# A change to a kernel

A Trainium2 kernel in raw Bass. Each change is traced through the code before it is run; then its result is given, and at the end why.

## The inputs

From the reference program:

~~~python
D_MODEL = 1024
BATCH = 1
SEQ = 1024
DEPTH = 1
DEC_BATCH = 8
DEC_SEQ = 4
PAST_LEN = 8192
PAGE_SIZE = 128
H_A = 4
HD_A = 128
D_A = H_A * HD_A
CONV_W = 4
GDN_CHUNK = 64
H_B = 4
DH_B = 64
D_B = H_B * DH_B
SGU_CHUNK = 128
H_C = 4
N_C = 64
D_C = H_C * N_C
RANK_W = 64
RANK_A = 64
RANK_G = 128
D_MIX = D_A + D_B + D_C
AB_SPLITS = (D_A, D_A, D_A, D_A, H_A, H_A, D_B, D_B)
C_SPLITS = (D_C, D_C, D_C, RANK_W, RANK_A, RANK_G)
C_OFF = sum(AB_SPLITS)
N_C_IN = sum(C_SPLITS)
N_IN = C_OFF + N_C_IN
N_GROUPS = 4
EXPERTS_PER_GROUP = 4
N_EXPERTS = N_GROUPS * EXPERTS_PER_GROUP
TOP_K_IN_GROUP = 2
D_FF_E = 512
NORM_EPS = 1e-6
LN_EPS = 1e-5
GN_EPS = 64e-5
kernel_name = "hymba_style_gdn_sgu_rwkv7_hmoe_step"
~~~

The reference program's inputs, by name, type and shape:

~~~text
x_prompt: float32 [1, 1024, 1024]
x_sample: float32 [8, 4, 1024]
state_gdn: float32 [1, 8, 4, 128, 128]
state_gdn_conv: float32 [1, 8, 3, 1536]
state_rwkv: float32 [1, 8, 4, 64, 64]
state_rwkv_shift: float32 [1, 8, 1024]
norm_mix: float32 [1, 1024]
norm_ffn: float32 [1, 1024]
norm_final: float32 [1024]
w_in: float32 [1, 1024, 3592]
gdn_conv_w: float32 [1, 4, 1536]
gdn_a_log: float32 [1, 4]
gdn_dt_bias: float32 [1, 4]
gdn_norm_w: float32 [1, 128]
sgu_ln_w: float32 [1, 256]
sgu_ln_b: float32 [1, 256]
sgu_w: float32 [1, 4, 128, 128]
sgu_b: float32 [1, 4, 128]
rwkv_mu: float32 [1, 1024]
rwkv_w0: float32 [1, 256]
rwkv_w_up: float32 [1, 64, 256]
rwkv_a0: float32 [1, 256]
rwkv_a_up: float32 [1, 64, 256]
rwkv_g_up: float32 [1, 128, 256]
rwkv_k_k: float32 [1, 256]
rwkv_k_a: float32 [1, 256]
rwkv_r_k: float32 [1, 4, 64]
rwkv_ln_w: float32 [1, 256]
rwkv_ln_b: float32 [1, 256]
w_out: float32 [1, 1024, 1024]
router_group_w: float32 [1, 1024, 4]
router_group_b: float32 [1, 4]
router_expert_w: float32 [1, 1024, 16]
router_expert_b: float32 [1, 16]
expert_w_gate: float32 [1, 16, 1024, 512]
expert_w_up: float32 [1, 16, 1024, 512]
expert_w_down: float32 [1, 16, 512, 1024]
~~~

## The kernel

This version passes the check below. Parts that the changes do not touch are left out, as marked.

~~~python
from contextlib import ExitStack
import math
import numpy as np
import concourse.bass as bass
from concourse import mybir
ds = bass.ds
F32 = mybir.dt.float32
U32 = mybir.dt.uint32
I32 = mybir.dt.int32
ALU = mybir.AluOpType
ACT = mybir.ActivationFunctionType
AX_X = mybir.AxisListType.X
P = 128
D = 1024
KD = D // P
SEQ = 1024
NT = SEQ // P
NB, TB = 8, 4
NS = NB * TB
NTOK = SEQ + NS
NEXT = NTOK + NB
TILES = NT + 1
# ... lines 23 to 122 left out
def build(nc, A, O, debug=None):
    with ExitStack() as root:
        root.enter_context(nc.allow_non_contiguous_dma(reason="small transposed parameters and state rows"))
        def sems(prefix, names):
            return Names(**{n: root.enter_context(nc.semaphore(prefix + n)) for n in names})
        s = Names(**{n: nc.alloc_semaphore(name="s_" + n) for n in SEMS})
        ps = root.enter_context(nc.psum_tensor("ps", [P, 8, 512], F32))
        C = Ctx(nc, root)
        m = Names()
        m.ident, m.ones, m.causal, m.blk64 = (C.sb(n, P, P) for n in ("ident", "ones", "causal", "blk64"))
# ... lines 133 to 146 left out
        Q = Ctx(nc, persist)
        qkv = Q.sb("qkv", P, 12, NTOK)
        zg = Q.sb("zg", P, 4, NTOK)
        ub = Q.sb("ub", P, 2, NTOK)
        cb = Q.sb("cb", P, 8, NTOK)
# ... lines 152 to 156 left out
        pre = [Q.sb(f"pre_{u}", P, 3 + SEQ + NB * (3 + TB)) for u in range(2)]
        kk = [pre[c][:, 0:NTOK] for c in range(2)]
# ... lines 159 to 169 left out
        hT = T.sb("hT", P, KD, NEXT)
        wbuf = [T.sb(f"w_in_{u}", P, KD, P) for u in range(2)]
        wg = T.sb("w_gate_cols", P, KD, 32)
# ... lines 173 to 185 left out
        at = {b: n for n, b in enumerate(order)}
# ... lines 187 to 191 left out
        stage = qkv[:].rearrange("p a n -> p (a n)")
        rowtab = stage[0:NROWS, 0:P]
        cs_in = stage[0:NB * 3, 640:640 + 3 * DA]
        hp_in = stage[0:NB, 2176:2176 + D]
        x = [stage[:, 3200 + i * D:3200 + (i + 1) * D] for i in range(NT)] + [zg[:, 1, 0:D]]
        junk = zg[:, 0, 0:D]
        dg = [bb[:, 0, u * P:u * P + P] for u in range(2)]
        sguw = lw[:, 0, 0:H * P].rearrange("p (h n) -> p h n", h=H)
        last_rows = lw[0:1 + NB, 1, 0:D]
        acc2 = zg[:, 2:4, :]
        acc = [acc2[:, u, :] for u in range(2)]
        sq, rs, dtmp, kc_part = acc[0], acc[1], lw[:, 0, :], zg[:, 1, :]
        XB = 3 + SEQ
        cbf, vbf = cb[:].rearrange("p a n -> p (a n)"), vbn[:].rearrange("p a n -> p (a n)")
# ... lines 206 to 215 left out
            return ps[:, 3 * u:3 * u + 3, :]
        p1.close()
# ... lines 218 to 224 stand in the diff
        with nc.Block() as block:
            @block.sync
# ... lines 227 to 286 left out
            def _(pe):
                def scaled_tile(i):
# ... lines 289 to 292 left out
                    for k in range(KD):
# ... lines 294 to 301 left out
                def chunk(b, c):
                    w, n = wbuf[weighted.index(b) % 2], CH if c < 2 else CH + NB
                    for k in range(KD):
                        last = pe.matmul(pbank(b)[:, c, 0:n], w[:, k, :], hT[:, k, c * CH:c * CH + n], start=(k == 0), stop=(k == KD - 1))
# ... lines 306 to 332 left out
                def mix(i):
# ... lines 334 to 344 left out
                    last.then_inc(s.mix, 1)
# ... lines 346 to 469 left out
            def _(act):
# ... lines 471 to 517 left out
                def norm(n):
                    if n >= 1:
                        act.wait_ge(s.nrm_done, n)
                    for c in range(3):
                        act.wait_ge(s.nrm, 3 * n + c + 1)
                        act.activation(rs[:, c * CH:c * CH + CH], ps[:, 6 + (n + c) % 2, 0:CH], ACT.Ln, bias=L2_EPS).then_inc(s.nrm_ln, 1)
                    act.drain()
                    act.activation(rs, rs, ACT.Exp, scale=-0.5).then_inc(s.rs, 1)
# ... lines 526 to 531 left out
                for j in range(12):
                    out_conv(j)
                    act.wait_ge(s.conv, j + 1)
                    act.activation(qkv[:, j, :], acc[j % 2], ACT.Silu).then_inc(s.silu, 1)
# ... lines 536 to 553 left out
                act.activation(cb[:, 7, :], cb[:, 7, :], ACT.Sigmoid).then_inc(s.drv, 1)
# ... lines 555 to 592 left out
                def out_z3(c):
                    act.wait_ge(s.zt, c + 1)
                    act.activation(zg[:, 3, c * CH:c * CH + CH], ps[:, (4, 5, 4)[c], 0:CH], ACT.Silu).then_inc(s.zte, 1)
                prompt.act_tiles(act, out_z3)
            @block.vector
            def _(dve):
# ... lines 599 to 613 left out
                def channels(i):
                    n, b = rows(i), 4 + 2 * (i % 2)
                    dve.wait_ge(s.xT, i + 1)
                    dve.tensor_tensor(hT[:, :, tokens(i):tokens(i) + n], ps[:, b:b + 2, :].rearrange("p a (k n) -> p (a k) n", n=P)[:, :, 0:n],
                                      bc(vec("norm_mix", 0, KD), 2, n), ALU.mult).then_inc(s.hT, 1)
# ... lines 619 to 630 left out
                def last_tokens(half):
                    dve.wait_ge(s.shT, half + 1)
                    dve.tensor_copy(last_rows[:, half * 512:half * 512 + 512], ps[0:1 + NB, 7, :]).then_inc(s.shc, 1)
# ... lines 634 to 663 left out
                def gate(i):
                    t0, k, n = batches[i]
                    dve.wait_ge(s.mix, i + 1)
# ... lines 667 to 739 left out
                for c in range(2):
                    dve.tensor_scalar(kk[c], cb[:, 2 + c, :], vec("rwkv_k_k", c), None, ALU.mult).then_inc(s.kr, 1)
# ... lines 742 to 750 left out
                for c in range(2):
                    dve.scalar_tensor_tensor(kc_part, bb[:, c, :], vec("rwkv_k_a", c), cb[:, 2 + c, :], ALU.mult, ALU.mult)
                    dve.drain()
                    dve.scalar_tensor_tensor(cb[:, 2 + c, :], cb[:, 2 + c, :], m.omka[:, c:c + 1], kc_part, ALU.mult, ALU.add).then_inc(s.kc, 1)
# ... lines 755 to 784 left out
        xy = F.sb("residual", P, TILES, D)
# ... lines 786 to 791 left out
        moe_sems = sems("e_", MOE_SEMS)
        output_stage(nc, A, O, sems("o_", TAIL_SEMS), early, moe_sems, ps, m, g, xy, route, h2_rows, sum_rows, gc_sample)
        experts(nc, A, moe_sems, ps, m, g, route, h2_rows, sum_rows)
        combine(nc, A, O, sems("f_", FIN_SEMS), g, sum_rows)
# ... lines 796 to 801 left out
def prompt_stage(st, nc, A, O, s, pr, z3, early, ps, m, g, gc_rows):
# ... lines 803 to 821 left out
    Z, Zp = sb("Z", P, 2, P), sb("Z_decayed", P, 2, P)
    (TA, TTA), (TC, TTC) = ((i[:, 0], i[:, 1]) for i in inv)
    sq, yb = XA, XC
    def cols(t):
        return slice(t * P, t * P + P)
# ... lines 827 to 840 left out
    flat = lambda a: a.rearrange("p h n -> p (h n)")
# ... lines 842 to 845 left out
    def pool_tiles(pool):
        def decays(e):
# ... lines 848 to 853 left out
            pool.tensor_tensor(ax[:], ac[:], g.lw[:, :, cols(e)], ALU.subtract).then_inc(s.aex, 1)
        def keys(e):
# ... lines 856 to 860 left out
            pool.tensor_tensor(KB[:, :, 0, :], g.cb[:, 2:4, cols(e)], e2[:], ALU.mult)
            pool.tensor_tensor(KB[:, :, 1, :], g.bb[:, :, cols(e)], e2[:], ALU.mult).then_inc(s.rkb, 1)
            if e >= 2:
                pool.wait_ge(s.y1, e - 1)
            for j in range(2):
                pool.tensor_tensor(KR[e % 2][:, j, 0, :], g.kk[j][:, cols(e)], ax[:, j, :], ALU.mult)
            pool.tensor_tensor(KR[e % 2][:, :, 1, :], g.cb[:, 0:2, cols(e)], ac[:], ALU.mult).then_inc(s.krk, 1)
# ... lines 868 to 881 left out
        for t in range(-1, NT):
            u, e = t + 1, t + 2
            if t == NT - 1:
                pool.memset(g.lw[:, :, 0:SEQ], 0.0).then_inc(early.zz, 1)
            if t >= 0:
# ... lines 887 to 889 left out
                pool.tensor_tensor(Zp[:], Z[:], el[:, :, t:t + 1].to_broadcast([P, 2, P]), ALU.mult).then_inc(s.zp, 1)
            if u < NT:
# ... lines 892 to 899 left out
                if t >= 0:
                    pool.wait_ge(s.ks, t + 1)
                else:
                    pool.wait_ge(pr.zt, 3)
                    pool.memset(S[:], 0.0)
                    pool.memset(Z[:], 0.0).then_inc(s.init, 1)
                pool.tensor_tensor(kd[:], g.qkv[:, 4:8, cols(u)], gq[u % 2][:], ALU.mult)
                pool.drain()
                pool.tensor_tensor(gq[u % 2][:], g.qkv[:, 0:4, cols(u)], gq[u % 2][:], ALU.mult).then_inc(s.kqd, 1)
            if t >= 0:
                pool.tensor_tensor(rk[:], g.cb[:, 0:2, cols(t)], g.cb[:, 2:4, cols(t)], ALU.mult)
# ... lines 911 to 914 left out
            if t >= 0:
                pool.wait_ge(s.og, t + 1)
                pool.wait_ge(s.rs, t + 1)
                pool.tensor_tensor(g.zg[:, :, cols(t)], g.zg[:, :, cols(t)], sq[:], ALU.mult).then_inc(s.odA, 1)
# ... lines 919 to 921 left out
            if t >= 0:
# ... lines 923 to 930 left out
                pool.drain()
                pool.tensor_tensor(g.cb[:, 6:8, cols(t)], g.cb[:, 6:8, cols(t)], yd[:], ALU.mult).then_inc(s.odC, 1)
# ... lines 933 to 938 stand in the diff
            now, nxt = t + 1, u + 1
            c = cols(u)
            if state:
                pe.wait_ge(s.kqd, now)
# ... lines 943 to 949 left out
                last.then_inc(s.ks, 1)
# ... lines 951 to 954 left out
                for j in range(2):
                    o = ps[:, 5, j * P:j * P + P]
                    pe.matmul(o, KR[t % 2][:, j, 0, :], Z[:, j, :], start=True, stop=False)
# ... lines 958 to 961 left out
            if prep:
# ... lines 963 to 965 left out
                for h in range(H):
                    pe.matmul(bank(6)[:, h, :], g.qkv[:, 4 + h, c], g.qkv[:, 4 + h, c], start=True, stop=True)
                    last = pe.matmul(bank(7)[:, h, :], g.qkv[:, 4 + h, c], g.qkv[:, h, c], start=True, stop=True)
# ... lines 969 to 983 left out
            if prep:
# ... lines 985 to 992 left out
                for j in range(2):
                    last = pe.transpose(ps[:, 1, j * P:j * P + P], g.cb[:, 4 + j, c], m.ident[:])
                last.then_inc(s.tokT, 1)
            if state:
# ... lines 997 to 1003 left out
                for j in range(2):
                    pe.matmul(ps[:, 5, 256 + j * P:256 + j * P + P], Z[:, j, :], KR[t % 2][:, j, 1, :], start=True, stop=False)
                    for x in range(2):
                        hp = slice(64 * x, 64 * x + 64)
# ... lines 1008 to 1011 left out
            def gram(y, b0):
                for h in range(H):
                    r = slice(64 * (h % 2), 64 * (h % 2) + 64)
# ... lines 1015 to 1046 left out
            def norm_sum():
                pe.wait_ge(s.sqo, now)
                pe.wait_ge(s.Sup, now)
                pe.matmul(ps[:, 4, :], m.ones[:], flat(sq[:]), start=True, stop=True).then_inc(s.osum, 1)
            def y_mean():
                pe.wait_ge(s.yc, now)
                pe.wait_ge(s.z, now)
                pe.matmul(ps[:, 5, 0:256], m.blk64[:], flat(yb[:]), start=True, stop=True).then_inc(s.ymu, 1)
            def bonus():
                pe.wait_ge(s.bon, now)
                pe.wait_ge(s.yd, now)
                pe.matmul(ps[:, 5, 256:512], m.blk64[:], flat(rk[:]), start=True, stop=True).then_inc(s.xb, 1)
            def y_var():
                pe.wait_ge(s.sqy, now)
# ... lines 1061 to 1070 stand in the diff
                last = pe.transpose(ps[:, 7, h * P:h * P + P], g.qkv[:, 8 + h, c], m.ident[:])
            last.then_inc(s.trv, 1)
# ... lines 1073 to 1105 left out
            for k in range(1, NLEV + 1):
# ... lines 1107 to 1125 left out
                if k == 2:
# ... lines 1127 to 1131 left out
                    for h in range(H):
                        last = pe.transpose(ps[:, 6, h * P:h * P + P], g.qkv[:, 4 + h, c], m.ident[:])
                    last.then_inc(s.trk, 1)
                pe.wait_ge(s.mA, w)
                (t_level(TTA, yx[0][k - 1], 0, k) if k < NLEV else t_top(TA, TTA, 0)).then_inc(s.UA, 1)
                pe.wait_ge(s.mC, w)
# ... lines 1138 to 1145 stand in the diff
            act.wait_ge(s.rkb, e)
        for j in range(2):
# ... lines 1148 to 1164 left out
    def act_tiles(act, out_z3):
        for t in range(-1, NT):
# ... lines 1167 to 1169 left out
            if state:
                act.wait_ge(s.xq, now)
                act.activation(flat(XC[:]), ps[:, 5, 0:256], ACT.Copy).then_inc(s.xc, 1)
# ... lines 1173 to 1177 left out
            if state:
                act.wait_ge(s.pp, now)
                act.activation(flat(PC[:]), ps[:, 5, 256:512], ACT.Copy, scale=-1.0).then_inc(s.pc, 1)
            if prep:
# ... lines 1182 to 1185 left out
                act.activation(flat(tokV[:]), ps[:, 1, 0:256], ACT.Copy).then_inc(s.tokc, 1)
            if not state:
                out_z3(0)
            if state:
                act.wait_ge(s.z, now)
                act.activation(flat(yb[:]), ps[:, 5, 256:512], ACT.Copy).then_inc(s.yc, 1)
# ... lines 1192 to 1205 left out
            if prep:
                act.wait_ge(s.trv, nxt)
# ... lines 1208 to 1211 left out
                act.activation(flat(TA), ps[:, 0, 0:256], ACT.Copy).then_inc(s.TA1, 1)
                act.wait_ge(s.fC, nxt)
                act.activation(flat(TC), ps[:, 2, 0:256], ACT.Copy).then_inc(s.TC1, 1)
            if state:
                act.wait_ge(s.osum, now)
                act.activation(flat(sq[:]), ps[:, 4, :], ACT.Ln, scale=1.0 / HA, bias=NORM_EPS)
# ... lines 1218 to 1221 left out
            if prep:
                act.wait_ge(s.trk, nxt)
# ... lines 1224 to 1226 left out
            if state:
# ... lines 1228 to 1230 left out
                act.activation(flat(sy[:]), ps[:, 5, 0:256], ACT.Ln, scale=1.0 / HC, bias=GN_EPS)
# ... lines 1232 to 1254 left out
    def dve_tiles(dve):
# ... lines 1256 to 1263 left out
        for t in range(-1, NT):
# ... lines 1265 to 1267 left out
            if state:
                dve.wait_ge(s.ks, now)
# ... lines 1270 to 1277 left out
                for j in range(2):
                    for x in range(2):
                        r = slice(64 * x, 64 * x + 64)
                        last = dve.scalar_tensor_tensor(Z[r, j, r], ps[r, 5, j * P + 64 * x:j * P + 64 * x + 64], el[r, j, t:t + 1],
                                                        Zp[r, j, r], ALU.mult, ALU.add)
# ... lines 1283 to 1296 left out
            if state:
                dve.wait_ge(s.sqo, now)
                dve.scalar_tensor_tensor(g.zg[:, :, cols(t)], bank(6), g.vec("gdn_norm_w"), g.zg[:, :, cols(t)], ALU.mult, ALU.mult).then_inc(s.og, 1)
# ... lines 1300 to 1310 left out
            def bonus_v():
                dve.wait_ge(s.xb, now)
                dve.tensor_tensor(rk[:], two(ps[:, 5, 256:512]), g.cb[:, 4:6, cols(t)], ALU.mult).then_inc(s.bv, 1)
# ... lines 1314 to 1322 left out
            for k in range(1, NLEV + 1):
# ... lines 1324 to 1340 left out
                    bonus_v()
                if k < NLEV:
# ... lines 1343 to 1349 stand in the diff
                sp.wait_ge(s.o, e - 1)
            if e == 1:
# ... lines 1352 to 1366 stand in the diff
        sp.dma_start(O["gdn_prompt"][0, 0].rearrange("h k v -> k h v"), S[:]).then_inc(s.out, 16)
        sp.wait_ge(s.fin, 1)
        for x in range(2):
            r = slice(64 * x, 64 * x + 64)
            sp.dma_start(O["rwkv_prompt"][0, 0].rearrange("(c x) v k -> x v c k", x=2)[x], Zp[r, :, r]).then_inc(s.out, 16)
# ... lines 1372 to 1374 left out
TAIL_SEMS = """zeros xo i4 gql mk mkc zt zc scan aex e123 krb krk eg kqd dtp dexp gA gAd kdc gC gCd tokc tt1 fl t1 yl ym wl tt2 X xq Xc xc vn pp vnew pc
o y on ysc yn oT bon yT sout tokm vm sc dS Sup dz zadd zdec zo zof st_out w x0 x1 wr wrn out x2 h2 h2p hT hTd h2o0 h2o1 lg lgd rs chosen tot rank
exd ex row slot id table once""".split()
def sample_views(g):
    S = [g.qkv[:, 8 + h, 0:SEQ].rearrange("p (b v) -> p b v", b=NB) for h in range(H)]
# ... lines 1380 to 1385 stand in the diff
def output_stage(nc, A, O, s, pre, moe_sems, ps, m, g, xy, route, h2_rows, sum_rows, gc_sample):
    wo = g.qkv[:, 0:KD, 0:D]
    S, zin, Z = sample_views(g)
    vm = g.bb[:, 0, 0:SEQ].rearrange("p (b v) -> p b v", b=NB)
# ... lines 1390 to 1396 stand in the diff
    where = lambda i: sm if order[i] == NT else slice(order[i] * P, order[i] * P + P)
    LAST = TILES - 1
    W = NG + NE
    with ExitStack() as st:
        T = Ctx(nc, st)
        ssq = T.sb("ffn_ssq", P, TILES, 2)
        wr = T.sb("w_router", P, KD, NG + NE)
# ... lines 1404 to 1430 left out
        wide = lambda a: g.cb[:, 3, a * P:a * P + P]
        kdec, Xs, vnew, on, sj = (wide(a) for a in range(5))
        gch, eg, egn = (wide(a).rearrange("p (h n) -> p h n", h=H) for a in range(5, 8))
        tok = g.cb[:, 2, 0:192].rearrange("p (x k) -> p x k", x=3)
        XC, PC, yc, yn = (g.cb[:, 2, 192 + a * HC:256 + a * HC] for a in range(4))
        LT, tl, TT1, T1, Ym, TT2, MR = (g.cb[:, 2, 448 + a * 64:512 + a * 64].rearrange("p (x n) -> p x n", x=2) for a in range(7))
        LB, at, atq, gct = (g.cb[:, 2, 896 + a * NS:928 + a * NS] for a in range(4))
# ... lines 1438 to 1444 left out
        q = [slice(NS * h, NS * h + NS) for h in range(H)]
        r = [slice(64 * (h % 2), 64 * (h % 2) + 64) for h in range(H)]
# ... lines 1447 to 1458 left out
        with nc.Block() as block:
            @block.sync
            def _(sp):
# ... lines 1462 to 1469 left out
                sp.dma_start(xy[:, 2:NT, :], A["x_prompt"][0, 2 * P:SEQ].rearrange("(t p) d -> p t d", p=P)).then_inc(s.x1, 16)
                sp.dma_start(xy[0:NS, NT, :], A["x_sample"].rearrange("b t d -> (b t) d")).then_inc(s.x1, 16)
# ... lines 1472 to 1488 left out
                for h in range(H):
                    for a in range(2):
# ... lines 1491 to 1497 stand in the diff
                sp.wait_ge(s.h2o0, 16 * ((TILES + 1) // 2))
                sp.wait_ge(s.h2o1, 16 * (TILES // 2))
                sp.wait_ge(s.xo, 16 * (TILES + 2))
            @block.gpsimd
            def _(pool):
# ... lines 1503 to 1510 left out
                pool.tensor_tensor(KB[:, :, 0, :], g.cb[:, 2:4, sm], e2[:], ALU.mult)
# ... lines 1512 to 1514 left out
                pool.tensor_tensor(KR[:, :, 1, :], g.cb[:, 0:2, sm], ac[:], ALU.mult)
# ... lines 1516 to 1521 left out
                pool.tensor_tensor(windows(kbm[:]), by_seq(g.qkv[:, 4:8, sm]), by_seq(egn), ALU.mult)
                pool.tensor_tensor(windows(qbm[:]), by_seq(g.qkv[:, 0:4, sm]), by_seq(eg), ALU.mult).then_inc(s.kqd, 1)
# ... lines 1524 to 1534 left out
                for h in range(H):
                    zz = Z[r[h], :, :, h // 2, r[h]]
                    last = pool.tensor_tensor(zz, zz, bc(el[r[h], h // 2, :].rearrange("p (q b) -> p q b", q=2), 3, HC), ALU.mult)
                last.then_inc(s.zdec, 1)
                pool.wait_ge(s.row, 1)
                for c in range(2):
                    of_c = slice(c * TILES, c * TILES + TILES)
                    pool.tensor_tensor(Aid[:, of_c], Arow[:, of_c], behind[:], ALU.mult).then_inc(s.id, 1)
            @block.tensor
# ... lines 1544 to 1550 stand in the diff
                    if ks[-1] == KD - 1:
                        last.then_inc(s.out, 1)
                def transposes(i, halves=(0, 1)):
                    n = rows(i)
                    if i == LAST:
                        pe.wait_ge(s.zof, 1)
                    elif i >= 1:
                        pe.wait_ge(s.hT, i)
                        pe.wait_ge(s.lgd, i)
                    for a in halves:
                        pe.wait_ge(s.x2, 2 * i + a + 1)
                        for k in range(4):
                            last = pe.transpose(xT_of(i, a)[:, k, 0:n], x_tile(i)[:, (4 * a + k) * P:(4 * a + k + 1) * P], m.ident[0:n, 0:n])
                    last.then_inc(s.h2p, 1)
                def router(i, halves=(0, 1)):
                    n, u = rows(i), i % 2
                    if i == 0:
                        pe.wait_ge(s.wrn, 1)
                    for a in halves:
                        if i == LAST and a == 1:
                            pe.wait_ge(s.hTd, 1)
                        else:
                            pe.wait_ge(s.hT, i + 1)
                        for k in range(4 * a, 4 * a + 4):
                            last = pe.matmul(ps[0:n, logit_bank(i), 0:W], h2T[u][:, k, 0:n], wr[:, k, :], start=(k == 0), stop=(k == KD - 1))
                    if halves[-1] == 1:
                        last.then_inc(s.lg, 1)
                def both(dst, w, cols, start=False, stop=False):
                    for c in range(2):
                        last = pe.matmul(dst, w, sel[:, c, cols].rearrange("p t e -> p (t e)"), start=start and c == 0, stop=stop and c == 1)
                    return last
                def ranks_first():
                    pe.wait_ge(s.chosen, 1)
                    n = (NT - 1) * NE
                    both(counts[:, 0:n], strict[:], slice(0, NT - 1), start=True)
                    pe.matmul(counts[:, 0:n], m.ones[:], before_t[:, 0:NT - 1].rearrange("p t e -> p (t e)"), start=False, stop=True)
                def ranks_last():
# ... lines 1588 to 1590 left out
                    both(totals, m.ones[:], slice(NT - 1, NT))
                    both(totals, m.ones[:], slice(NT, TILES), stop=True).then_inc(s.tot, 1)
                    both(counts[:, a:b], strict[:], slice(NT - 1, NT), start=True)
                    pe.matmul(counts[:, a:b], m.ones[:], before_t[:, NT - 1], start=False, stop=True)
                    both(counts[:, b:c], strict[:], slice(NT, TILES), start=True)
                    pe.matmul(counts[:, b:c], m.ones[:], before_t[:, NT - 1], start=False, stop=False)
                    both(counts[:, b:c], m.ones[:], slice(NT - 1, NT), stop=True).then_inc(s.rank, 1)
                def state_in():
                    pe.wait_ge(pre.z, 16 * 2 * H)
# ... lines 1600 to 1604 left out
                def masks_by_head():
# ... lines 1606 to 1613 left out
                    for a, src in enumerate((g.beta_all, g.gcum, g.kdf)):
# ... lines 1615 to 1617 left out
                def grams_a():
                    pe.wait_ge(s.zc, 2)
                    qk = g.qkv[:].rearrange("p (x h) n -> p h x n", x=3)
                    for h in range(H):
                        pe.matmul(ps[q[h], 5, 0:64].rearrange("p (x n) -> p x n", x=2), g.qkv[:, 4 + h, sm], qk[:, h, 0:2, sm], start=True, stop=True)
                    for h in range(H):
                        last = pe.matmul(ps[q[h], 5, 128:256], g.qkv[:, 4 + h, sm], m.ident[:], start=True, stop=True)
                    last.then_inc(s.gA, 1)
                def grams_c():
# ... lines 1627 to 1631 left out
                    for y in range(3):
                        for h in range(H):
                            src = KB[r[h], h // 2, y, :] if y < 2 else g.cb[r[h], 4 + h // 2, sm]
# ... lines 1635 to 1650 left out
                def residuals():
                    pe.wait_ge(s.kqd, 1)
                    pe.wait_ge(pre.s, 16 * H)
                    for h in range(H):
                        pe.matmul(ps[q[h], 7, 0:P], g.qkv[:, 8 + h, sm], m.ident[:], start=True, stop=False)
# ... lines 1656 to 1660 left out
                    for b in range(NB):
                        for h in range(H):
                            pe.matmul(ps[q[h], 6, 0:HC], krm[:, 0, h // 2, NS * b:NS * b + NS], Z[:, b // 4, b % 4, h // 2, r[h]], start=b == 0, stop=False)
# ... lines 1664 to 1676 left out
                def outputs():
# ... lines 1678 to 1686 left out
                    for b in range(NB):
                        for h in range(H):
                            pe.matmul(ps[q[h], 5, 0:HC], krm[:, 1, h // 2, NS * b:NS * b + NS], Z[:, b // 4, b % 4, h // 2, r[h]], start=b == 0, stop=False)
# ... lines 1690 to 1701 left out
                def gdn_state(half):
                    if half == 0:
# ... lines 1704 to 1708 left out
                    for h in range(H):
                        last = pe.matmul(ps[:, 4 + h, :], kdec[q[h], :], vm[q[h], 4 * half:4 * half + 4, :].rearrange("p b v -> p (b v)"), start=True, stop=True)
# ... lines 1711 to 1718 left out
                def state_out():
                    pe.wait_ge(s.zdec, 1)
                    for b in range(NB):
                        for j in range(2):
                            a = 2 * b + j
# ... lines 1724 to 1775 stand in the diff
                router(7)
                project(8, 1, range(4, KD))
                ranks_first()
                router(8, (0,))
                transposes(8, (1,))
                router(8, (1,))
# ... lines 1782 to 1791 left out
            def _(act):
                def norm(i):
                    n, u = rows(i), i % 2
                    act.wait_ge(s.x2, 2 * i + 2)
                    if i >= 2:
                        act.wait_ge((s.h2o0, s.h2o1)[u], 16 * (i // 2))
                    act.activation(h2[u][0:n, :], x_tile(i), ACT.Square, accum_out=ssq[0:n, i, 0:1])
                    act.drain()
                    act.activation(ssq[0:n, i, 1:2], ssq[0:n, i, 0:1], ACT.Ln, scale=1.0 / D, bias=NORM_EPS)
                    act.drain()
                    act.activation(ssq[0:n, i, 0:1], ssq[0:n, i, 1:2], ACT.Exp, scale=-0.5).then_inc(s.rs, 1)
                    act.drain()
                    act.activation(h2[u][0:n, :], x_tile(i), ACT.Copy, scale=ssq[0:n, i, 0:1]).then_inc(s.h2, 1)
                def to_channels(i):
                    n, u = rows(i), i % 2
                    act.wait_ge(s.h2p, i + 1)
                    if i >= 2:
                        act.wait_ge(s.lg, i - 1)
                    for a in range(1 if i == LAST else 2):
                        last = act.activation(h2T[u][:, 4 * a:4 * a + 4, 0:n], xT_of(i, a)[:, :, 0:n], ACT.Copy)
                    last.then_inc(s.hT, 1)
                act.wait_ge(s.zt, 1)
                for a in range(4):
                    act.activation(g.cb[:, 4 + a // 2, (a % 2) * 512:(a % 2) * 512 + 512], ps[:, 4 + a, :], ACT.Copy).then_inc(s.zc, 1)
# ... lines 1816 to 1830 left out
                norm(0)
                act.wait_ge(s.fl, 1)
                act.activation(T1.rearrange("p x n -> p (x n)"), ps[:, 4, 0:64], ACT.Copy).then_inc(s.t1, 1)
                to_channels(0)
                norm(1)
                to_channels(1)
                norm(2)
# ... lines 1838 to 1843 left out
                to_channels(2)
                norm(3)
# ... lines 1846 to 1861 left out
                to_channels(3)
                norm(4)
                to_channels(4)
# ... lines 1865 to 1876 stand in the diff
                for a, (t0, t1) in enumerate(parts):
                    act.wait_ge(s.exd, a + 1)
                    act.activation(route.exps[:, t0:t1], route.exps[:, t0:t1], ACT.Exp).then_inc(s.ex, 1)
            @block.vector
# ... lines 1881 to 1887 stand in the diff
                    n, t = rows(i), order[i]
                    dve.wait_ge(s.lg, i + 1)
# ... lines 1890 to 1894 left out
                for j in range(2):
                    last = dve.scalar_tensor_tensor(srk[:, j, :], g.cb[:, j, sm], g.vec("rwkv_r_k", j), g.cb[:, 2 + j, sm], ALU.mult, ALU.mult)
# ... lines 1897 to 1920 left out
                dve.tensor_tensor(behind[:], bc(ids[:], 2, ROWS_SLOT), bc(spare[:], 1, TILES), ALU.subtract)
                dve.drain()
# ... lines 1923 to 1928 stand in the diff
                dve.wait_ge(s.gql, 16 * (H + 1))
                dve.tensor_scalar(at, gct, GC, 0.0, ALU.subtract, ALU.min).then_inc(s.dtp, 1)
                dve.wait_ge(s.dexp, 1)
                dve.tensor_tensor(at, at, RW[:, NS:2 * NS], ALU.mult)
                dve.drain()
# ... lines 1934 to 1940 stand in the diff
                dve.tensor_tensor(LB, ps[:, 6, 96:128], RW[:, NS:2 * NS], ALU.mult).then_inc(s.gCd, 1)
                dve.drain()
# ... lines 1943 to 1974 stand in the diff
                dve.tensor_tensor(sbv[:], ps[:, 4, 256:256 + 2 * NS].rearrange("p (a n) -> p a n", a=2), g.cb[:, 4:6, sm], ALU.mult)
                for j in range(2):
                    dve.tensor_scalar(srk[:, j, :], ps[:, 5 + j, 256:256 + NS], g.vec("rwkv_ln_w", j), g.vec("rwkv_ln_b", j), ALU.mult, ALU.add)
                dve.drain()
# ... lines 1979 to 1985 stand in the diff
                    for h in range(H):
                        a = S[h][:, 4 * half:4 * half + 4, :]
# ... lines 1988 to 2004 stand in the diff
                    dve.drain()
                    return r
                el = L[:, :, NG:W].rearrange("p t (g e) -> p t e g", e=EPG)
# ... lines 2008 to 2028 left out
                def exponents(t0, t1):
                    dve.tensor_reduce(gmx[:, t0:t1], L[:, t0:t1, 0:NG], AX_X, ALU.max)
                    for c in range(2):
                        dve.tensor_tensor(by_place(sel2[:, c, t0:t1]), by_place(sel[:, c, t0:t1]), el[:, t0:t1], ALU.mult)
                    dve.drain()
# ... lines 2034 to 2042 stand in the diff
                step(dve.tensor_tensor, sels[:, 0:NT - 1], sel[:, 0, 0:NT - 1], sel[:, 1, 0:NT - 1], ALU.add)
                for t in range(NT - 1):
# ... lines 2045 to 2047 left out
                residual(8, 1)
# ... lines 2049 to 2073 left out
                for c in range(2):
                    of_c = slice(c * TILES, c * TILES + TILES)
# ... lines 2076 to 2090 left out
def expert_weight_buffers(g):
    flat, cbf, zgf = (b[:].rearrange("p a n -> p (a n)") for b in (g.qkv, g.cb, g.zg))
    wgu = [b[:, 0:2 * KD * FF].rearrange("p (x k f) -> p x k f", x=2, k=KD) for b in (flat, cbf)]
    wd = [b.rearrange("p (k d) -> p k d", d=D) for b in (flat[:, 2 * KD * FF:2 * KD * FF + FF * KD], zgf[:, 0:FF * KD])]
    return wgu, wd
def load_gate_up(sp, A, buf, e, sem):
    for x, name in enumerate(("expert_w_gate", "expert_w_up")):
        sp.dma_start(buf[:, x], A[name][0, e].rearrange("(k p) f -> p k f", p=P)).then_inc(sem, 16)
def third_gate_up(g):
    spans, k0 = [], 0
    for b, n in ((g.lw, 2), (g.bb, 2), (g.ub, 2), (g.kk[0], 1), (g.kk[1], 1)):
        f = b if n == 1 else b[:].rearrange("p a n -> p (a n)")
        spans.append((k0, n, f[:, 0:n * 2 * FF].rearrange("p (k x f) -> p k x f", x=2, f=FF)))
        k0 += n
    return spans
def load_third_gate_up(sp, A, spans, e, sem):
    for k0, n, buf in spans:
        for x, name in enumerate(("expert_w_gate", "expert_w_up")):
            sp.dma_start(buf[:, :, x], A[name][0, e, k0 * P:(k0 + n) * P, :].rearrange("(k p) f -> p k f", p=P)).then_inc(sem, 16)
def load_down(sp, A, buf, e, sem):
    sp.dma_start(buf, A["expert_w_down"][0, e].rearrange("(k p) d -> p k d", p=P)).then_inc(sem, 16)
def experts(nc, A, s, ps, m, g, route, h2_rows, sum_rows):
    with ExitStack() as st:
        T = Ctx(nc, st)
        QD, QF = D // 4, FF // 4
# ... lines 2116 to 2126 left out
        wd.append(T.sb("third_w_down", P, 4, D)[:])
        by_block = [[w[:, :, k] for k in range(KD)] for w in wgu] + [[buf[:, k] for _, n, buf in spans for k in range(n)]]
# ... lines 2129 to 2325 left out
def combine(nc, A, O, s, g, sum_rows):
    with ExitStack() as st:
        T = Ctx(nc, st)
        flat = g.qkv[:].rearrange("p a n -> p (a n)")
# ... lines 2330 to 2399 left out
~~~

## The check

Each version is built for the chip and then run in the instruction-level simulator with its race detector on. The run must end, and the outputs must be finite and agree with the reference within bounds. A version can fail by a data race, a semaphore race, a deadlock, NaN or inf, wrong values, a read of memory that it has not written, or a refusal by the build. The simulator fills memory that was never written with NaN and refuses most reads of bytes that still belong to an earlier tile.

## Change 1, to the kernel above

~~~diff
--- before.py
+++ after.py
@@ -218,7 +218,7 @@
         v_stack.close()
         g = Names(qkv=qkv, zg=zg, ub=ub, cb=cb, lw=lw, bb=bb, kk=kk, vec=vec, g_all=g_all, beta_all=beta_all,
                             gcum=gcum, kdf=kdf, gl_all=gl_all, glS=glS)
-        early = sems("pre_", "zz z s w".split())
+        early = sems("pre_", "zz z s w v out".split())
         prompt_sems = Names(**{n: nc.alloc_semaphore(name="tp_" + n) for n in PROMPT_SEMS})
         p2 = root.enter_context(ExitStack())
         prompt = prompt_stage(p2, nc, A, O, prompt_sems, s, at["z3"] + 1, early, ps, m, g, gc_rows)
@@ -933,6 +933,14 @@
             if e < NT:
                 masked(e)
     def pe_tiles(pe, columns_z3):
+        wo, mix = g.qkv[:, 0:KD, 0:D], mixed_rows(g)
+        def first_project(half, k0, k1):
+            if k0 == 0:
+                pe.wait_ge((early.w, early.v)[half], 16)
+            for k in range(k0, k1):
+                last = pe.matmul(ps[:, half, :], mix[k][:, cols(0)], wo[:, k, half * 512:half * 512 + 512], start=(k == 0), stop=(k == KD - 1))
+            if k1 == KD:
+                last.then_inc(early.out, 1)
         for t in range(-1, NT):
             u = t + 1
             state, prep = t >= 0, u < NT
@@ -1061,10 +1069,15 @@
                 pe.wait_ge(s.bv, now)
                 pe.matmul(ps[:, 5, 0:256], m.blk64[:], flat(sy[:]), start=True, stop=True).then_inc(s.yvar, 1)
             if not prep:
+                first_project(0, 0, 3)
                 norm_sum()
+                first_project(0, 3, 5)
                 y_mean()
+                first_project(0, 5, KD)
                 bonus()
+                first_project(1, 0, 2)
                 y_var()
+                first_project(1, 2, 4)
                 continue
             pe.wait_ge(s.atT, nxt)
             for h in range(H):
@@ -1138,8 +1151,9 @@
                 (t_level(TTC, yx[1][k - 1], 2, k) if k < NLEV else t_top(TC, TTC, 2)).then_inc(s.UC, 1)
         pe.wait_ge(s.z, NT)
         for j in range(2):
-            last = pe.transpose(ps[:, 0, j * P:j * P + P], Z[:, j, :], m.ident[:])
+            last = pe.transpose(ps[:, 7, j * P:j * P + P], Z[:, j, :], m.ident[:])
         last.then_inc(s.stT, 1)
+        first_project(1, 4, KD)
     def exps(act, e):
         act.wait_ge(s.aex, e + 1)
         if e >= 1:
@@ -1343,7 +1357,7 @@
                     dve.wait_ge(s.UC, w)
                     updates(1, 2, k).then_inc(s.uC, 1)
         dve.wait_ge(s.stT, 1)
-        dve.tensor_copy(flat(Zp[:]), ps[:, 0, 0:256]).then_inc(s.fin, 1)
+        dve.tensor_copy(flat(Zp[:]), ps[:, 7, 0:256]).then_inc(s.fin, 1)
     def sp_tiles(sp):
         for e in range(NT):
             if e >= 2:
@@ -1352,15 +1366,17 @@
                 sp.wait_ge(pr.zt, 3)
             sp.dma_start(gq[e % 2][:], gc_rows[e * H:e * H + H, :].partition_broadcast(P)).then_inc((s.gq0, s.gq1)[e % 2], 16)
         S_in, z_in, _ = sample_views(g)
+        sp.wait_ge(s.trv, NT)
+        sp.wait_ge(s.trk, NT)
+        sp.wait_ge(s.kqd, NT)
+        for half, sem in enumerate((early.w, early.v)):
+            c = slice(half * 512, half * 512 + 512)
+            sp.dma_start(g.qkv[:, 0:KD, c], A["w_out"][0, :, c].rearrange("(k p) d -> p k d", p=P)).then_inc(sem, 16)
         sp.wait_ge(early.zz, 1)
         for h in range(H):
             r = slice(64 * (h % 2), 64 * (h % 2) + 64)
             for q in range(2):
                 sp.dma_start(z_in[r, q, :, h // 2, r], A["state_rwkv"][0, 4 * q:4 * q + 4, h].rearrange("b v k -> v b k")).then_inc(early.z, 16)
-        sp.wait_ge(s.trv, NT)
-        sp.wait_ge(s.trk, NT)
-        sp.wait_ge(s.kqd, NT)
-        sp.dma_start(g.qkv[:, 0:KD, 0:D], A["w_out"][0].rearrange("(k p) d -> p k d", p=P)).then_inc(early.w, 16)
         for h in range(H):
             sp.dma_start(S_in[h], A["state_gdn"][0, :, h].rearrange("b k v -> k b v")).then_inc(early.s, 16)
         sp.wait_ge(s.Sup, NT)
@@ -1380,6 +1396,8 @@
     zin = g.lw[:, :, 0:SEQ].rearrange("p q (b c k) -> p q b c k", b=4, c=2)
     Z = g.cb[:, 4:6, 0:SEQ].rearrange("p q (b c k) -> p q b c k", b=4, c=2)
     return S, zin, Z
+def mixed_rows(g):
+    return [g.zg[:, k, :] for k in range(4)] + [g.ub[:, k, :] for k in range(2)] + [g.cb[:, 6 + k, :] for k in range(2)]
 def row_choice_views(g):
     n, ub, bb = 2 * TILES, *(b[:].rearrange("p a n -> p (a n)") for b in (g.ub, g.bb))
     return ub[:, 0:n * ROWS_SLOT].rearrange("p (a n) -> p a n", n=ROWS_SLOT), bb[:, 0:n * TABLE].rearrange("p (a n) -> p a n", n=TABLE)
@@ -1390,7 +1408,7 @@
     tokm = g.bb[:, 1, 0:SEQ].rearrange("p (x b v) -> p x b v", x=2, b=NB)
     h2T = [g.kk[u][:, 0:D].rearrange("p (k n) -> p k n", k=KD) for u in range(2)]
     h2 = [g.cb[:, u, 0:D] for u in range(2)]
-    mix = [g.zg[:, k, :] for k in range(4)] + [g.ub[:, k, :] for k in range(2)] + [g.cb[:, 6 + k, :] for k in range(2)]
+    mix = mixed_rows(g)
     sm = slice(SEQ, NTOK)
     order = list(range(NT - 1)) + [NT, NT - 1]
     rows = lambda i: P if order[i] < NT else NS
@@ -1491,7 +1509,7 @@
                         sp.dma_start(O["rwkv_sample"][0, 4 * a:4 * a + 4, h].rearrange("b v k -> v b k"), zin[r[h], a, :, h // 2, r[h]]).then_inc(s.st_out, 16)
                 out_rows(LAST)
                 wgu, wd = expert_weight_buffers(g)
-                sp.wait_ge(s.out, 2 * TILES)
+                sp.wait_ge(s.out, 2 * (TILES - 1))
                 load_gate_up(sp, A, wgu[0], 0, moe_sems.g0)
                 sp.wait_ge(s.st_out, 16 * 3 * H)
                 load_down(sp, A, wd[0], 0, moe_sems.d0)
@@ -1544,7 +1562,7 @@
             def _(pe):
                 def project(i, half, ks=range(KD)):
                     n = rows(i)
-                    if i >= 1 and ks[0] == 0:
+                    if ks[0] == 0:
                         pe.wait_ge(s.x2, 2 * (i - 1) + half + 1)
                     for k in ks:
                         last = pe.matmul(ps[0:n, half, :], mix[k][:, where(i)], wo[:, k, half * 512:half * 512 + 512], start=(k == 0), stop=(k == KD - 1))
@@ -1724,52 +1742,49 @@
                             last = pe.transpose(ps[:, 4 + a // 4, (a % 4) * P:(a % 4) * P + P], Z[:, b // 4, b % 4, j, :], m.ident[:])
                     last.then_inc(s.zo, 1)
                 state_in()
-                pe.wait_ge(pre.w, 16)
-                project(0, 0)
+                project(1, 0)
                 masks_by_head()
                 grams_a()
-                project(0, 1)
+                project(1, 1)
                 grams_c()
-                project(1, 0)
+                project(2, 0)
                 flip()
-                project(1, 1)
+                project(2, 1)
                 transposes(0)
                 level_y()
-                project(2, 0)
+                project(3, 0)
                 router(0)
                 level_t()
-                project(2, 1)
+                project(3, 1)
                 transposes(1)
                 residuals()
-                project(3, 0)
+                project(4, 0)
                 router(1)
                 solves()
-                project(3, 1)
+                project(4, 1)
                 transposes(2)
                 outputs()
-                project(4, 0)
+                project(5, 0)
                 router(2)
-                project(4, 1)
+                project(5, 1)
                 transposes(3)
                 back_to_channels()
-                project(5, 0)
+                project(6, 0)
                 router(3)
                 gdn_state(0)
-                project(5, 1)
+                project(6, 1)
                 transposes(4)
                 gdn_state(1)
-                project(6, 0)
+                project(7, 0)
                 router(4)
                 rwkv_state()
-                project(6, 1)
                 transposes(5)
-                project(7, 0)
+                project(7, 1)
                 router(5)
+                transposes(6)
+                project(8, 0)
+                router(6)
                 state_out()
-                transposes(6)
-                project(7, 1)
-                router(6)
-                project(8, 0)
                 transposes(7)
                 project(8, 1, range(4))
                 transposes(8, (0,))
@@ -1865,12 +1880,12 @@
                 norm(5)
                 to_channels(5)
                 norm(6)
+                to_channels(6)
+                norm(7)
                 act.wait_ge(s.zo, 1)
                 for a in range(4):
                     last = act.activation(g.lw[:, a // 2, (a % 2) * 512:(a % 2) * 512 + 512], ps[:, 4 + a, :], ACT.Copy)
                 last.then_inc(s.zof, 1)
-                to_channels(6)
-                norm(7)
                 to_channels(7)
                 to_channels(8)
                 norm(8)
@@ -1881,7 +1896,10 @@
             def _(dve):
                 def residual(i, half):
                     n = rows(i)
-                    dve.wait_ge(s.out, 2 * i + half + 1)
+                    if i == 0:
+                        dve.wait_ge(pre.out, half + 1)
+                    else:
+                        dve.wait_ge(s.out, 2 * (i - 1) + half + 1)
                     x = x_tile(i)[:, half * 512:half * 512 + 512]
                     dve.tensor_tensor(x, x, ps[0:n, half, :], ALU.add).then_inc(s.x2, 1)
                 def logits(i):
@@ -1923,6 +1941,8 @@
                 dve.tensor_scalar(behind[:, NT, :], behind[:, NT, :], valid[:], None, ALU.mult)
                 dve.wait_ge(s.x0, 16)
                 residual(0, 0)
+                residual(0, 1)
+                residual(1, 0)
                 dve.wait_ge(s.mk, 1)
                 dve.tensor_copy(mk[:], ps[:, 4, 0:171]).then_inc(s.mkc, 1)
                 dve.drain()
@@ -1934,7 +1954,7 @@
                 dve.wait_ge(s.gA, 1)
                 dve.scalar_tensor_tensor(LT[:, 0, :], ps[:, 5, 32:64], BETA, at, ALU.mult, ALU.mult)
                 dve.tensor_tensor(atq, ps[:, 5, 0:32], at, ALU.mult).then_inc(s.gAd, 1)
-                residual(0, 1)
+                residual(1, 1)
                 dve.wait_ge(s.gC, 1)
                 dve.tensor_tensor(MR.rearrange("p a n -> p (a n)"), ps[:, 6, 0:64], RW, ALU.mult)
                 dve.tensor_copy(LT[:, 1, :], ps[:, 6, 64:96])
@@ -1943,32 +1963,32 @@
                 dve.tensor_tensor(tl, LT, bc(LEV0, 1, 2), ALU.mult)
                 dve.drain()
                 dve.tensor_tensor(TT1, bc(EYE, 1, 2), tl, ALU.subtract).then_inc(s.tt1, 1)
-                residual(1, 0)
+                dve.wait_ge(s.x1, 32)
+                residual(2, 0)
                 dve.wait_ge(s.wr, 16 * 4)
                 dve.tensor_tensor(wr[:], wr[:], bc(g.vec("norm_ffn", 0, KD), 2, W), ALU.mult).then_inc(s.wrn, 1)
-                residual(1, 1)
+                residual(2, 1)
                 dve.wait_ge(s.yl, 1)
                 dve.tensor_tensor(Ym, ps[:, 4, 64:128].rearrange("p (x n) -> p x n", x=2), bc(FM, 1, 2), ALU.mult).then_inc(s.ym, 1)
-                dve.wait_ge(s.x1, 32)
-                residual(2, 0)
+                residual(3, 0)
                 logits(0)
                 dve.wait_ge(s.wl, 1)
                 dve.tensor_tensor(TT2, TT1, ps[:, 4, 128:192].rearrange("p (x n) -> p x n", x=2), ALU.subtract).then_inc(s.tt2, 1)
-                residual(2, 1)
-                residual(3, 0)
+                residual(3, 1)
+                residual(4, 0)
                 logits(1)
                 dve.wait_ge(s.vn, 1)
                 dve.tensor_scalar(vnew, ps[:, 7, P:2 * P], BETA, None, ALU.mult).then_inc(s.vnew, 1)
-                residual(3, 1)
+                residual(4, 1)
                 dve.wait_ge(s.y, 1)
                 dve.tensor_reduce(sy[:, 0:1], ps[:, 5, 0:HC], AX_X, ALU.add)
                 dve.drain()
                 dve.tensor_scalar(sy[:, 0:1], sy[:, 0:1], -1.0 / HC, None, ALU.mult)
                 dve.drain()
                 dve.tensor_scalar(yc, ps[:, 5, 0:HC], sy[:, 0:1], None, ALU.add).then_inc(s.ysc, 1)
-                residual(4, 0)
+                residual(5, 0)
                 logits(2)
-                residual(4, 1)
+                residual(5, 1)
                 dve.wait_ge(s.oT, 1)
                 dve.scalar_tensor_tensor(g.zg[:, :, sm], ps[:, 7, 0:P].rearrange("p (h n) -> p h n", h=H), g.vec("gdn_norm_w"), g.zg[:, :, sm], ALU.mult, ALU.mult)
                 dve.wait_ge(s.yT, 1)
@@ -1979,7 +1999,7 @@
                 dve.tensor_tensor(srk[:], srk[:], sbv[:], ALU.add)
                 dve.drain()
                 dve.tensor_tensor(g.cb[:, 6:8, sm], g.cb[:, 6:8, sm], srk[:], ALU.mult).then_inc(s.sout, 1)
-                residual(5, 0)
+                residual(6, 0)
                 logits(3)
                 def state_add(half):
                     dve.wait_ge(s.dS, half + 1)
@@ -1988,17 +2008,17 @@
                         last = dve.tensor_tensor(a, a, ps[:, 4 + h, :].rearrange("p (b v) -> p b v", b=4), ALU.add)
                     last.then_inc(s.Sup, 1)
                 state_add(0)
-                residual(5, 1)
+                residual(6, 1)
                 state_add(1)
-                residual(6, 0)
+                residual(7, 0)
                 logits(4)
                 dve.wait_ge(s.dz, 1)
                 for h in range(H):
                     zz = Z[r[h], :, :, h // 2, r[h]]
                     last = dve.tensor_tensor(zz, zz, ps[r[h], 4 + h // 2, :].rearrange("p (q b v) -> p q b v", q=2, b=4), ALU.add)
                 last.then_inc(s.zadd, 1)
-                residual(6, 1)
-                residual(7, 0)
+                residual(7, 1)
+                residual(8, 0)
                 logits(5)
                 def step(f, *a):
                     r = f(*a)
@@ -2034,9 +2054,7 @@
                     dve.tensor_tensor(route.exps[:, t0:t1, 0:NG], L[:, t0:t1, 0:NG], bc(gmx[:, t0:t1], 2, NG), ALU.subtract)
                     step(dve.tensor_reduce, top[:, :, t0:t1], sel2[:, :, t0:t1], AX_X, ALU.add)
                     dve.tensor_tensor(route.exps[:, t0:t1, NG], top[:, 1, t0:t1], top[:, 0, t0:t1], ALU.subtract).then_inc(s.exd, 1)
-                residual(7, 1)
                 logits(6)
-                residual(8, 0)
                 dve.drain()
                 choose(*parts[0])
                 dve.drain()
~~~

### Trace

1. Hunks in order.
   - `early` gains semaphores `v` and `out`.
   - `pe_tiles` gains `first_project(half, k0, k1)`: PSUM bank 0 or 1, `mix[k][:, cols(0)]`, `wo` in `qkv[:, 0:8, 0:1024]`, increment of `early.out`.
   - The `if not prep` branch (t = 7) interleaves pieces of it.
   - The final Z transposes move from bank 0 to bank 7, and the DVE copy follows. The last piece comes after them.
   - `sp_tiles` issues the w_out load in two halves (`early.w`, `early.v`) ahead of the `early.zz` wait.
   - `mixed_rows` is factored out.
   - The `s.out` wait before `load_gate_up` drops from 18 to 16.
   - `project` always waits on `s.x2` when its k range starts at 0.
   - The output stage's PE order loses project(0,*) and the `pre.w` wait. Projections shift one tile earlier and `state_out` moves after `router(6)`.
   - ACT moves the `zo` copies after `norm(7)`.
   - DVE `residual(0, half)` waits `pre.out`, others wait `s.out >= 2*(i-1)+half+1`. The residual calls shift.

2. Is the weight load safe against readers of q and k? It waits `s.trv`, `s.trk` and `s.kqd` at NT = 8. The eighth `trk` comes from the last PE k transpose of u = 7, after the kk and kq matmuls on the same in-order queue. The eighth `kqd` follows pool's `kd` and `gq` products. The load no longer waits behind `zz`, but the printed readers of `qkv[:, 0:8, 0:1024]` are all covered by those three waits. Readers in omitted lines cannot be checked.

3. Does PE see finished `zg` and `cb` columns for tile 0? At t = 7 it has passed `pe.wait_ge(s.kqd, now)` with now = 8. Pool produces kqd 8 in its t = 6 trip, after `odA` and `odC` of t = 0. On GPSIMD each core works through its instructions in order and an instruction completes when all cores are done, so the older products are complete. `ub` is not written in the printed pool code. Its `gate` writes sit on DVE before `dve_tiles`, and PE's DVE-produced operands come later on that FIFO queue. This closes on the printed lines.

4. Do the banks collide? Bank 1 holds token transposes only under `if prep`, and ACT copies them out with `tokc`. Bank 0 holds the A levels, also only under prep. The final A inverse, read out of bank 0 by ACT, must be ready before PE uses it at t = 7. The lines with that wait are left out. Bank 7's last reader is also in omitted lines; `pe.wait_ge(s.z, NT)` stands before the new transposes. Nothing printed shows a conflict.

5. Start and stop flags: half 0 runs k = 0..2, 3..4, 5..7 and half 1 runs 0..1, 2..3, 4..7. Only k = 0 starts and only k = 7 stops. The other matmuls between the pieces go to banks 4, 5 and 7. The Trainium skill makes the cleared zone one bank times its quadrants, so no partial sum is cleared. `early.out` reaches 1 then 2, which matches `pre.out, half + 1`.

6. Counters in the output stage: project(1,0) is the first `s.out` increment, and 8 tiles × 2 = 16 matches `2 * (TILES - 1)`. project(i, half) waits x2 at `2*(i-1)+half+1`, that is, residual(i-1, half), which frees the bank. project(1,0) needs x2 = 1 from residual(0,0), which needs only `pre.out` and `x0`. This closes.

7. Run the PE and DVE queues together, first trips.
   - PE project(1,0) gives out 1; DVE residual(1,0) takes it and goes on to `mk`, which PE's masks supply.
   - PE project(1,1) needs x2 = 2, already there.
   - PE project(2,0) needs x2 = 3 from residual(1,0), and DVE residual(2,0) comes after `tt1`, which `flip` needs.
   - transposes(1) needs `lgd` 1: DVE runs residual(3,0) (out 5, project(3,0) already issued), then logits(0). router(0) supplies `lg` 1.

   This advances.

8. Middle trip. PE: project(6,0), router(3), gdn_state(0), project(6,1), transposes(4), gdn_state(1). DVE: residual(6,0) on out 11, logits(3), state_add(0), residual(6,1) on out 12, state_add(1). transposes(4) needs `lgd` 4, from logits(3), which lies before state_add(0). Then project(7,0) gives out 13, residual(7,0) takes it, logits(4) takes lg 5 from router(4), and DVE waits `dz`. PE issues `rwkv_state` after router(4). This advances.

9. Last trips. PE order is now:
   `rwkv_state()`, `transposes(5)`, `project(7, 1)`, `router(5)`, `transposes(6)`, `project(8, 0)`.
   DVE order is now:
   `zadd`, `residual(7, 1)`, `residual(8, 0)`, `logits(5)`.
   - transposes(5): `lgd` 5 came from logits(4). Passes.
   - project(7,1): x2 >= 14, from residual(6,1). Passes and gives out 14.
   - residual(7,1): `s.out >= 2*6+1+1 = 14`. Passes, x2 = 16.
   - router(5) waits `hT` 6, which ACT supplies from `to_channels(5)`. It gives lg 6.
   - residual(8,0): `s.out >= 2*7+0+1 = 15`. The increments so far are projects (1,0) through (7,1), which is 14. The fifteenth is project(8,0).
   - transposes(6): 6 is not LAST (8), so it runs `pe.wait_ge(s.hT, i)` and `pe.wait_ge(s.lgd, i)`, that is, `lgd >= 6`.

   Who supplies `lgd` 6? The calls logits(0)..logits(4) have run. The sixth is logits(5), which stands behind residual(8,0) on DVE.

10. Could `lgd` already stand at 6? The line with its increment is omitted. The name and the wait `lgd >= i` for transposes(i) pair one increment with each logits(i-1) call, as `lg` is paired with router by `dve.wait_ge(s.lg, i + 1)`. On that count it stands at 5. In the version before, logits(5) followed residual(7,0), whose projection preceded router(5), so the same wait was met. Now PE waits for logits(5), DVE waits in residual(8,0) for project(8,0), and project(8,0) stands behind transposes(6) on PE. DVE is strict FIFO and PE runs its waits in program order, so neither can pass.

11. Remaining places. The ACT move puts `to_channels(6)` and `norm(7)` before `zo`, consistent with `state_out` after router(6). ACT cannot break the cycle, as `to_channels(6)` itself waits for `h2p` 7 from transposes(6). `sp` only waits further downstream. The prompt-stage hunks show no printed fault.

12. Ranking: the prompt-stage overlap has only unprinted spots and no shown fault. The PE/DVE cycle of step 9 is independent of timing and is met on every schedule: transposes(6) on `lgd` 6, logits(5) behind residual(8,0) on out 15, project(8,0) behind transposes(6). The forecast is a hang in the output stage.

Verdict before the run: it deadlocks (chance of passing: 4 in 100).

### Result

The version deadlocked.

~~~text
DeadlockException: Deadlock detected!
simulate(): machine quiescent with 8 timeline(s) still parked — deadlock:
  Core 0: DVE waits for PE, PE waits for DVE.
  The program has branches, so an instruction said to be still to come may never run.
  Core 0: DVE is stuck at I-8323 (TensorTensor, kernel.py:1904): o_out (Sem117) is 14 and must be >= 15. PE I-7884 (Matmult, kernel.py:1568) would add 1, but comes 16 instructions after I-7866, where PE is stuck; 1 more instruction would add to it.
  Core 0: PE is stuck at I-7866 (EventSemaphore, just before kernel.py:1581): o_lgd (Sem126) is 5 and must be >= 6. DVE I-8326 (TensorScalarPtr, kernel.py:1909) would add 1, but comes 2 instructions after I-8323, where DVE is stuck; 3 more instructions would add to it.
  Core 0: PL is stuck at I-7313 (TensorTensor, kernel.py:1560): o_row (Sem133) is 0 and must be >= 1. DVE I-8431 (TensorTensor, kernel.py:2091) would add 1, but comes 100 instructions after I-8323, where DVE is stuck.
  Core 0: SP is stuck at I-7252 (DMACopy, kernel.py:1492): o_h2 (Sem119) is 7 and must be >= 8. ACT I-8148 (Activation, kernel.py:1819) would add 1, but comes 10 instructions after I-8137, where ACT is stuck; 1 more instruction would add to it.
  Core 0: ACT is stuck at I-8137 (EventSemaphore, just before kernel.py:1826): o_h2p (Sem120) is 6 and must be >= 7. PE I-7875 (Matmult, kernel.py:1581) would add 1, but comes 8 instructions after I-7866, where PE is stuck; 3 more instructions would add to it.
~~~

## Trying a fix

Step 9 found it. DVE I-8323 is `residual(8, 0)`, with `o_out` 14 of 15; PE I-7866 is in `transposes(6)`, with `o_lgd` 5 of 6. SP, ACT and PL only follow. `logits(5)` must precede `residual(8, 0)`; this swap keeps every projection's place.

~~~diff
--- before.py
+++ after.py
@@ -2019,6 +2019,6 @@
                 last.then_inc(s.zadd, 1)
                 residual(7, 1)
+                logits(5)
                 residual(8, 0)
-                logits(5)
                 def step(f, *a):
                     r = f(*a)
~~~

`router(5)` stands before `transposes(6)`, so `logits(5)` can give `lgd` 6 with `out` at 14. PE then reaches `project(8, 0)`, whose wait for `x2` 15 `residual(7, 0)` already met, and `out` becomes 15. All increment totals stay as they were. The risk is a second fault behind the hang, in the moved `state_out`, its bank reuse or left-out waits; the printed order of `logits(6)`, `zo` and `zof` closes, so passing is likely. Chance of passing: 88 in 100.

The patched version passed the check.

The pass confirms that the swap ends the cycle and that the check finds no second fault behind it; the patched version was not run on a chip. It cures the fault and keeps every hunk's aim. The cause's "must precede" is too strong: moving `project(8, 0)` before `transposes(6)` on PE would also break the cycle, since `residual(7, 0)` already meets its `x2` wait.

## Why change 1 failed

The deciding rule is that each engine meets its waits in program order. It agrees with the code, the message and the Trainium skill's PSUM page: the VectorE queue is strict FIFO, and matmuls stay in program order. A chip would hang likewise (not run there). In the first kernel `logits(5)` followed `residual(7, 0)`, and both `project(7, 0)` and `router(5)` preceded `transposes(6)`.

The trace in hindsight. Steps 9 and 10 decided it and hold. Step 10 rested on the left-out line that increments `lgd`; the message settles it, since the next increment is a DVE instruction just behind the stuck residual. Step 11's claim that `to_channels(6)` waits for `h2p` 7 is confirmed by ACT stuck at 6. Step 7's remark that `flip` needs `tt1`, step 3's on `gate` writing `ub` and step 4's on the omitted bank waits rest on left-out lines. The patched version passed with the same prompt-stage lines, so the simulator raised nothing against those.

To carry over. When projections are shifted one tile earlier across two in-order queues, recount for each residual which project call supplies its `out` value, and check that no wait in front of that call needs something queued behind the residual.
